# Transformer block: two FFNs, S5 and three-branch attention mixer, embedding gate

A Trainium2 kernel in Tile, and a series of changes to it. Each change is traced through the code, then its result is given.

The kernel keeps the activations `h` in SBUF as eight 128-row slices of 512 tokens and streams packed weight units through the four `raw` slots, with `unit` handing them out in call order. ScalarE, with VectorE or GpSimd, splits most float32 matmul operands into float32r parts such as `hi` and `lo`, and `mm3` sums three products in a PSUM bank of tag A, B, C or D, two slots each. While the first FFN runs, the generator `s5_constants` is advanced between its tiles and writes the S5 tables to the DRAM tile `s5d`. The mixer is a set of generators for projections, the S5 scan, compression, scores and values, interleaved by `weave` and finished by `drain`. The order of the traced reads and writes of each tile fixes the semaphores, and a pool's slots are reused once their readers are done.

## The inputs

The reference program's inputs, by name, type and shape:

~~~text
x: float32 [1, 512, 1024]
p: float32 [1, 1, 512, 256]
norm_ffn1: float32 [1, 1024]
ffn1_w1: float32 [1, 1024, 2816]
ffn1_w3: float32 [1, 1024, 2816]
ffn1_w2: float32 [1, 2816, 1024]
norm_mix: float32 [1, 1024]
w_in: float32 [1, 1024, 1816]
cmp_pe_k: float32 [1, 32, 64]
cmp_pe_v: float32 [1, 32, 64]
cmp_wk1: float32 [1, 2048, 256]
cmp_wk2: float32 [1, 256, 64]
cmp_wv1: float32 [1, 2048, 256]
cmp_wv2: float32 [1, 256, 64]
s5_a_re: float32 [1, 32, 64]
s5_a_im: float32 [1, 32, 64]
s5_log_dt: float32 [1, 32]
s5_b_re: float32 [1, 32, 64, 16]
s5_b_im: float32 [1, 32, 64, 16]
s5_c_re: float32 [1, 32, 16, 64]
s5_c_im: float32 [1, 32, 16, 64]
s5_d: float32 [1, 32, 16]
s5_w_glu: float32 [1, 512, 512]
s5_b_glu: float32 [1, 512]
w_out: float32 [1, 1024, 1024]
norm_ffn2: float32 [1, 1024]
ffn2_w1: float32 [1, 1024, 2816]
ffn2_w3: float32 [1, 1024, 2816]
ffn2_w2: float32 [1, 2816, 1024]
norm_ple: float32 [1, 1024]
w_ple_gate: float32 [1, 1024, 1024]
w_ple: float32 [1, 256, 1024]
norm_final: float32 [1024]
~~~

## The kernel

This version passes the check below. Parts that the changes do not touch are left out, as marked.

~~~python
import math
from contextlib import ExitStack
import numpy as np
import concourse.bass as bass
import concourse.tile as tile
from concourse import mybir
from concourse._compat import with_exitstack
F32 = mybir.dt.float32
FR = mybir.dt.float32r
BF = mybir.dt.bfloat16
I32 = mybir.dt.int32
AF = mybir.ActivationFunctionType
OP = mybir.AluOpType
AX = mybir.AxisListType
D_MODEL = 1024
SEQ = 512
PLE_DIM = 256
D_FF = 2816
KT = D_MODEL // 128
FT_N = D_FF // 128
CHUNKS = [range(0, 6), range(6, 12), range(12, 17), range(17, 22)]
UNIT = 1024
NEG = -1e30
MAGIC = 12582912.0
LOG2E = 1.4426950408889634
NG = 32
GC = 4
NCH = NG // GC
def _ffn_order():
    order = []
    for c, fl in enumerate(CHUNKS):
        order.append(("up", fl[0]))
        if c:
            order.append(("down", c - 1))
        order.extend(("up", f) for f in fl[1:])
    order.append(("down", len(CHUNKS) - 1))
    return order
FFN_ORDER = _ffn_order()
def _unit_widths():
    w = []
    def ffn():
        for kind, i in FFN_ORDER:
            w.extend([UNIT, UNIT] if kind == "up" else [UNIT] * len(CHUNKS[i]))
# ... lines 44 to 53 left out
UNIT_W = _unit_widths()
UNIT_OFF = np.concatenate([[0], np.cumsum(UNIT_W)]).tolist()
@with_exitstack
def block_kernel(ctx: ExitStack, tc: tile.TileContext, a: dict, out: bass.AP):
    nc = tc.nc
    V, S, G, PE = nc.vector, nc.scalar, nc.gpsimd, nc.tensor
    PS = bass.MemoryType.PSUM
    pers = ctx.enter_context(tc.tile_pool(name="pers", bufs=1))
    ring = ctx.enter_context(tc.tile_pool(name="ring", bufs=1))
    psum = ctx.enter_context(tc.tile_pool(name="psum", bufs=2, space=PS))
    dram = ctx.enter_context(tc.tile_pool(name="dram", bufs=1, space=bass.MemoryType.DRAM))
    def bank(tag, shape=(128, 512), dt=F32):
        return psum.tile(list(shape), dt, tag=tag, name="ps_" + tag)
    h = pers.tile([128, KT, SEQ], F32, name="h")
    xv = a["xT"].rearrange("(k p) t -> p k t", p=128)
    gains = pers.tile([128, 4, KT], F32, name="gains")
    nc.scalar.dma_start(gains, a["gains"])
    raws, loads = {}, {}
    def load_unit(i, q):
        w = UNIT_W[i]
        raw = ring.tile([128, UNIT], F32, tag="raw", name="raw", bufs=4)
        src = a["wpack"][128 * UNIT_OFF[i]:128 * UNIT_OFF[i + 1]].rearrange("(p c) -> p c", c=w)
        loads[i] = q.dma_start(raw[:, :w], src)
        raws[i] = raw
# ... lines 78 to 84 left out
    ident = pers.tile([128, 128], F32, name="ident")
    nc.gpsimd.dma_start(ident, a["ident"])
    identb = pers.tile([128, 128], BF, name="identb")
    G.tensor_copy(identb, ident)
    ones = pers.tile([128, 128], F32, name="ones")
    G.memset(ones, 1.0)
    def mm(o, lhsT, rhs, start, stop, **kw):
        PE.matmul(o, lhsT, rhs, start=start, stop=stop, **kw)
    unit_i = [0]
    def unit(raw_only=False, keep=None, sub=None):
        i = unit_i[0]
        unit_i[0] += 1
        w = UNIT_W[i]
        if i not in raws:
            load_unit(i, nc.scalar)
        raw = raws.pop(i)
        if raw_only:
            return raw
        pool, n = (keep, 5) if keep else (ring, 3)
        hi = pool.tile([128, UNIT], FR, tag="hi", name="hi", bufs=n)
        lo = pool.tile([128, UNIT], FR, tag="lo", name="lo", bufs=n)
        for c in ((slice(0, 512), slice(512, w)) if i == 0 else (slice(0, w),)):
            S.copy(hi[:, c], raw[:, c])
            (sub or V).tensor_tensor(lo[:, c], raw[:, c], hi[:, c].bitcast(F32), OP.subtract)
        return hi, lo
    def mm3(o, wh, wl, xh, xl, first, last):
        mm(o, wh, xh, first, False)
        mm(o, wh, xl, False, False)
        mm(o, wl, xh, False, last)
    xpool = ctx.enter_context(tc.tile_pool(name="xpool", bufs=1))
    npool = ctx.enter_context(tc.tile_pool(name="npool", bufs=1))
    class Norm:
        def __init__(self, gi, split=True):
            self.gi = gi
            self.split = split
            if split:
                self.xh = xpool.tile([128, KT, SEQ], FR, tag="xh", name="xh")
                self.xl = xpool.tile([128, KT, SEQ], FR, tag="xl", name="xl")
            self.acc = npool.tile([128, SEQ], F32, tag="acc", name="acc", bufs=1)
        def split_k(self, k):
            g = gains[:, self.gi, k:k + 1]
            S.activation(self.xh[:, k, :], h[:, k, :], AF.Copy, scale=g)
            V.scalar_tensor_tensor(self.xl[:, k, :], h[:, k, :], g, self.xh[:, k, :].bitcast(F32),
                                   OP.mult, OP.subtract)
        def square(self, k, adder):
            if k == 0:
                S.activation(self.acc, h[:, k, :], AF.Square)
            else:
                sq = npool.tile([128, SEQ], F32, tag="sq", name="sq", bufs=1)
                S.activation(sq, h[:, k, :], AF.Square)
                adder.tensor_tensor(self.acc, self.acc, sq, OP.add)
        def feed(self, k):
            if self.split:
                self.split_k(k)
            self.square(k, V)
        def finish(self):
            self.ri, pb = rsqrt_rows([self.acc], 4)
            self.rb = npool.tile([128, SEQ], F32, tag="rb", name="rb", bufs=1)
            V.tensor_copy(self.rb, pb)
    def rsqrt_rows(parts, nb):
# ... lines 145 to 148 left out
        ms, ri, t = (npool.tile([128, 4], F32, tag=n, name=n, bufs=2)[:, :nb] for n in ("ms", "ri", "nt"))
# ... lines 150 to 154 left out
        dg = npool.tile([128, 4, 128], F32, tag="dg", name="dg")[:, :nb]
# ... lines 156 to 160 left out
    def dump_h():
        for k in range(KT):
            nc.sync.dma_start(out.rearrange("(k p) t -> p k t", p=128)[:, k, :], h[:, k, :])
    negh = pers.tile([128, 4], F32, name="negh")
    G.memset(negh, -0.5)
    def ffn(nrm, done, bg=None, first=None):
        wait = next(bg) if bg else None
        with tc.tile_pool(name="ffn", bufs=2, reuse_waits="tile") as fp:
            hid = {}
            def up(f):
# ... lines 171 to 179 left out
                t1 = fp.tile([128, SEQ], F32, tag="t1", name="t1")
                V.tensor_tensor(t1, z[0], nrm.rb, OP.mult)
                S.activation(t1, t1, AF.Silu)
                t3 = fp.tile([128, SEQ], F32, tag="t3", name="t3")
                V.tensor_tensor(t3, z[1], nrm.rb, OP.mult)
                V.tensor_tensor(t3, t1, t3, OP.mult)
                hh = fp.tile([128, SEQ], FR, tag="hh", name="hh", bufs=8)
                hl = fp.tile([128, SEQ], FR, tag="hl", name="hl", bufs=8)
# ... lines 188 to 204 left out
            for kind, i in FFN_ORDER:
                if kind == "up":
                    up(i)
                    for _ in range(2):
                        if wait is not None and i >= wait:
                            wait = next(bg, None)
                else:
                    down(CHUNKS[i], i == len(CHUNKS) - 1)
    s5d = dram.tile([128, NG, 512], F32, tag="s5d", name="s5d")
    fd, md, gd, cd, sd = (s5d[:, :, i:j] for i, j in ((0, 128), (128, 256), (256, 384), (384, 448), (448, 512)))
    r8 = pers.tile([128, NG], F32, name="r8")
    def s5_constants(sp):
        yield 3
        if True:
            def t32(name, n=1):
                return sp.tile([128, n, NG], F32, name=name) if n > 1 else sp.tile([128, NG], F32, name=name)
            def late(dst, src):
                with tc.issue_after(loads[7].ins):
                    nc.scalar.dma_start(dst, src)
            prm = t32("prm", 3)
            late(prm, a["s5_prm"])
            bx = sp.tile([128, 2, NG, 16], F32, tag="bx", name="bx")
            late(bx, a["s5_b"])
            cx = sp.tile([128, 2, NG, 16], F32, name="cx")
            late(cx, a["s5_c"])
            dk = sp.tile([16, NG], F32, name="dk")
            late(dk, a["s5_dT"])
            sgn = sp.tile([128, 2], F32, name="sgn")
# ... lines 233 to 235 left out
            def exp(dst, src, w):
                xc, kk, f, p = (sp.tile([128, w], F32, tag=f"ex{i}", name=f"ex{i}") for i in range(4))
                ii = sp.tile([128, w], I32, tag="exi", name="exi")
# ... lines 239 to 250 left out
            PI = (3.140625, 9.67502593994140625e-4, 1.50995798977e-7)
            def reduce_pi(x, k, ph, mult):
                V.tensor_scalar(k, ph, 1.0 / (mult * math.pi), MAGIC, OP.mult, OP.add)
                V.tensor_scalar(k, k, -MAGIC, None, OP.add)
                src = ph
                for c in PI:
                    V.scalar_tensor_tensor(x, k, -c * mult, src, OP.mult, OP.add)
                    src = x
# ... lines 259 to 268 left out
            J = 9
# ... lines 270 to 329 left out
            b2 = sp.tile([128, 2, NG, 16], F32, name="b2")
            bt = sp.tile([128, NG, 16], F32, tag="bt", name="bt")
            def bc(t):
                return t[:, :, None].to_broadcast([128, NG, 16])
            V.tensor_tensor(b2[:, 0], bx[:, 0], bc(qr), OP.mult)
            V.tensor_tensor(bt, bx[:, 1], bc(qs), OP.mult)
            V.tensor_tensor(b2[:, 0], b2[:, 0], bt, OP.add)
            V.tensor_tensor(b2[:, 1], bx[:, 1], bc(qr), OP.mult)
            V.tensor_tensor(bt, bx[:, 0], bc(qs), OP.mult)
            V.tensor_tensor(b2[:, 1], b2[:, 1], bt, OP.subtract)
            yield 1
            psn = t32("psn", 9)
            V.tensor_scalar(psn, pi, neg, None, OP.mult)
            ft = sp.tile([128, NG, 8, 16], F32, tag="big0", name="ft")
            for s_ in range(8):
                e = 7 - s_
                G.tensor_tensor(ft[:, :, s_, :], b2[:, 0], bc(pr[:, e]), OP.mult)
                G.tensor_tensor(bt, b2[:, 1], bc(psn[:, e]), OP.mult)
                G.tensor_tensor(ft[:, :, s_, :], ft[:, :, s_, :], bt, OP.add)
            yield 7
            fs = sp.tile([128, NG, 128], F32, tag="big1", name="fs")
            for g in range(0, NG, 4):
                p = bank("D")
                for j in range(4):
                    PE.transpose(p[:, j * 128:(j + 1) * 128], ft[:, g + j].rearrange("p s i -> p (s i)"), ident)
                S.copy(fs[:, g:g + 4].rearrange("p g n -> p (g n)"), p)
                if g % 8 == 4:
                    yield 0
            nc.gpsimd.dma_start(fd, fs)
            gt = sp.tile([128, NG, 9, 16], F32, tag="big0", name="gt")
            cp = sp.tile([128, NG, 16], F32, name="cp")
            ct = sp.tile([128, NG, 16], F32, tag="bt", name="ct")
            V.tensor_scalar(cp, cx[:, 0], pos, None, OP.mult)
            for k in range(9):
                G.tensor_tensor(gt[:, :, k, :], cp, bc(pr[:, k]), OP.mult)
                G.tensor_tensor(ct, cx[:, 1], bc(pi[:, k]), OP.mult)
                G.tensor_tensor(gt[:, :, k, :], gt[:, :, k, :], ct, OP.subtract)
            nc.gpsimd.dma_start(gd, gt[:, :, 1:9, :].rearrange("p g k o -> p g (k o)"))
            yield 12
            kt = sp.tile([16, NG, 128], F32, tag="big1", name="kt")
            for g in range(0, NG, 16):
                p = bank("D")
                for c in range(4):
                    for j in range(4):
                        mm(p[32 * j:32 * j + 16, c * 128:(c + 1) * 128], b2[:, 0, g + 4 * j + c, :],
                           gt[:, g + 4 * j + c, 0:8].rearrange("p k o -> p (k o)"), True, True)
                for j in range(4):
                    S.copy(kt[:, g + 4 * j:g + 4 * j + 4].rearrange("p g n -> p (g n)"), p[32 * j:32 * j + 16])
                yield 0
            dd = sp.tile([16, NG, 16], F32, name="dd")
            V.tensor_tensor(dd, ident[:16, None, :16].to_broadcast([16, NG, 16]),
                            dk[:, :, None].to_broadcast([16, NG, 16]), OP.mult)
            V.tensor_tensor(kt[:, :, 0:16], kt[:, :, 0:16], dd, OP.add)
            zz = sp.tile([128, NG, 112], F32, tag="big0", name="zz")
            G.memset(zz, 0.0)
            for s_ in range(8):
                w = 128 - 16 * s_
                nc.gpsimd.dma_start(md[16 * s_:16 * s_ + 16, :, 16 * s_:], kt[:, :, :w])
                if s_:
                    nc.gpsimd.dma_start(md[16 * s_:16 * s_ + 16, :, :16 * s_], zz[16 * s_:16 * s_ + 16, :, :16 * s_])
            tcs = sp.tile([128, 2, NG, 64], F32, tag="big1", name="tcs")
            tc_, ts_ = tcs[:, 0], tcs[:, 1]
            w1 = sp.tile([128, NG, 32], F32, tag="bx", name="w1")
            V.memset(tc_[:, :, 0:1], 1.0)
            V.memset(ts_[:, :, 0:1], 0.0)
            for j in range(6):
                n = 1 << j
                br = cs[:, 3 + j, :, None].to_broadcast([128, NG, n])
                bi = sn[:, 3 + j, :, None].to_broadcast([128, NG, n])
                sr, si = tc_[:, :, 0:n], ts_[:, :, 0:n]
# ... lines 400 to 410 left out
    state = {}
    def feed_next(gi, split=True):
        def done(m):
            if m == 0:
                state["n"] = Norm(gi, split)
            state["n"].feed(m)
        return done
    n1 = Norm(0)
    for k in range(KT):
        n1.split_k(k)
    first = unit()
    for k in range(KT):
        n1.square(k, G)
    with tc.tile_pool(name="s5c", bufs=1, reuse_waits="tile") as sp:
        bg = s5_constants(sp)
        ffn(n1, feed_next(1), bg, first)
        for _ in bg:
            pass
    if DEBUG_STOP == "ffn1":
        dump_h()
        return
    nm = state["n"]
    ud = dram.tile([512, 8, 64], F32, tag="ud", name="ud")
    qd = dram.tile([64, 8, SEQ], F32, tag="qd", name="qd")
    kd = dram.tile([64, 4, SEQ], F32, tag="kd", name="kd")
    kcd = dram.tile([64, 2, SEQ], F32, tag="kcd", name="kcd")
    vcd = dram.tile([2, 64, SEQ], F32, tag="vcd", name="vcd")
    def mixer(ctx):
        mp = ctx.enter_context(tc.tile_pool(name="mix", bufs=1, reuse_waits="tile"))
        maskq = mp.tile([128, 128], BF, name="maskq")
        maskk = mp.tile([128, 128], BF, name="maskk")
        cmq = mp.tile([128, 4, 32], BF, name="cmq")
        cmk = mp.tile([32, SEQ], BF, name="cmk")
        for dst, n in ((maskq, "maskq"), (maskk, "maskk"), (cmq, "cmaskq"), (cmk, "cmaskk")):
            G.dma_start(dst, a[n])
        sel = mp.tile([48, 8], F32, name="sel")
        nc.scalar.dma_start(sel, a["sel"])
        orow = mp.tile([48, 3], F32, name="orow")
        nc.scalar.dma_start(orow, a["orow"])
        pe = mp.tile([128, 2, 16], F32, name="pe")
        nc.scalar.dma_start(pe, a["pe"])
        w2 = mp.tile([128, 2, 2, 64], F32, name="w2")
        nc.scalar.dma_start(w2, a["cmp_w2"])
        bglu = mp.tile([128, 4], F32, name="bglu")
        nc.scalar.dma_start(bglu, a["b_glu"])
        KA = mp.tile([128, 4, SEQ], FR, name="KA")
        KB = mp.tile([128, 4, SEQ], FR, name="KB")
        KAc = mp.tile([128, 2, 32], FR, name="KAc")
        KBc = mp.tile([128, 2, 32], FR, name="KBc")
        VL = mp.tile([128, 4, 4, 128], FR, name="VL")
        VLc = mp.tile([32, 2, 128], FR, name="VLc")
        gp1 = mp.tile([128, 4, 24], F32, name="gp1")
# ... lines 463 to 465 left out
        zero = mp.tile([128, 64], F32, name="zero")
        G.memset(zero, 0.0)
        tp = ctx.enter_context(tc.tile_pool(name="tmp", bufs=1, reuse_waits="tile"))
        s5x = ExitStack()
        s5w = s5x.enter_context(tc.tile_pool(name="s5w", bufs=2, reuse_waits="tile"))
# ... lines 471 to 474 left out
        def proj(tag="A"):
            wu = unit(sub=G)
            o = bank(tag)
            for k in range(KT):
                sl = slice(k * 128, (k + 1) * 128)
                mm3(o, wu[0][:, sl], wu[1][:, sl], nm.xh[:, k, :], nm.xl[:, k, :], k == 0, k == KT - 1)
            return o
        run = {"before": [], "now": []}
        def act(*args, **kw):
            with ExitStack() as order:
                for ins in run["before"]:
                    order.enter_context(tc.issue_after(ins.ins))
                run["now"].append(S.activation(*args, **kw))
        def new_run(table=None):
            run["before"], run["now"] = run["now"][-8:], []
            if table:
                run["before"] = [tc.keep_in_program_order(S.preload_act_table_set(table))]
        def s5_input():
            for m in range(4):
                o = proj("AD"[m % 2])
                ut = mp.tile([128, 8, 64], F32, tag="ut", name="ut", bufs=2)
# ... lines 496 to 504 left out
        cosr = mp.tile([128, SEQ], F32, name="cosr")
        sinr = mp.tile([128, SEQ], F32, name="sinr")
        ropes = []
        for i in range(2):
            raw = tp.tile([128, SEQ], F32, tag=f"r{i + 1}", name="rope")
            nc.gpsimd.dma_start(raw, a["rope"][:, i])
            ropes.append(raw)
        u8 = s5w.tile([128, NG, 64], F32, tag="u8", name="u8", bufs=1)
        def s5_in(j):
            sc = s5w.tile([128, GC, 512], F32, tag="sc", name="sc", bufs=3)
# ... lines 515 to 517 left out
            for g in range(GC):
                mm(w[:, g], sc[:, g, 0:128], u8[:, GC * j + g], True, True)
            t1, t2 = (s5w.tile([128, GC, 64], F32, tag=n, name=n) for n in ("t1", "t2"))
            V.tensor_tensor(t1, w, co, OP.mult)
# ... lines 522 to 524 left out
            vv = s5w.tile([128, GC, 64], F32, tag="vv", name="vv")
            for g in range(GC):
                V.tensor_tensor_scan(vv[:, g], r8[:, GC * j + g:GC * j + g + 1].to_broadcast([128, 64]), t1[:, g],
                                     0.0, OP.mult, OP.add)
            x1, x2 = (s5w.tile([128, GC, 64], F32, tag=n, name=n) for n in ("t1", "t2"))
# ... lines 530 to 532 left out
            xx = s5w.tile([128, GC, 64], F32, tag="xx", name="xx")
            G.memset(xx[:, :, 0:1], 0.0)
            V.tensor_tensor(xx[:, :, 1:64], x1[:, :, 0:63], x2[:, :, 0:63], OP.add)
            return sc, xx
        def s5_out(j, yc, sc, xx):
            y = bank("D", (64, GC, 128))
            for g in range(GC):
                mm(y[:, g], u8[:, GC * j + g], sc[:, g, 128:256], True, False)
                mm(y[:, g], xx[:, g], sc[:, g, 256:384], False, True)
            half = slice(64 * (j % 2), 64 * (j % 2) + 64)
            S.copy(yc[:, :, half].rearrange("c t (g o) -> c g t o", o=16), y.rearrange("c g (t o) -> c g t o", o=16))
        def s5_back(m, yc):
            p = bank("D", (128, 8, 64))
            for t in range(8):
                PE.transpose(p[:, t], yc[:, t], ident[:64, :64])
            if m < 2:
                yt = mp.tile([128, SEQ], F32, tag="ut", name="yt", bufs=2)
            else:
                yt = npool.tile([128, SEQ], F32, tag=("sq", "dg")[m - 2], name="yt", bufs=1)
            S.copy(yt, p.rearrange("p t c -> p (t c)"))
            yts.append(yt)
        yts = []
        def s5_all():
            pend = s5_in(0)
            yield
            for j in range(NCH):
                nxt = s5_in(j + 1) if j + 1 < NCH else None
                yield
                if j % 2 == 0:
                    ysb = s5w.tile([64, 8, 128], F32, tag="ysb", name="ysb", bufs=1)
# ... lines 563 to 567 left out
        def rotary(dst, tag):
# ... lines 569 to 575 left out
            a1, b1, a2, b2 = (tp.tile([128, SEQ], F32, tag=n, name=n) for n in ("r1", "rb1", "r2", "r3"))
# ... lines 577 to 585 left out
        def kq():
            yield from rotary(kd, "A")
            for b in range(4):
                kf = mp.tile([128, SEQ], F32, tag="ra", name="kf", bufs=2)
                nc.sync.dma_start(kf[0:64], kd[:, b])
                nc.sync.dma_start(kf[64:128], kd[:, b])
                S.copy(KA[:, b], kf)
                V.tensor_tensor(KB[0:64, b], kf[0:64], KA[0:64, b].bitcast(F32), OP.subtract)
            yield from rotary(qd[:, 0:4], "B")
        def cmp_kv():
            o = proj()
            ta = mp.tile([128, SEQ], F32, tag="ra", name="ra", bufs=2)
            tb = tp.tile([128, SEQ], F32, tag="rb1", name="rb1")
# ... lines 599 to 608 left out
            ta = mp.tile([128, SEQ], F32, tag="ra", name="ra", bufs=2)
# ... lines 610 to 612 left out
        def v_gates():
            wv = [unit(sub=G) for _ in range(3)]
            for b in range(4):
                o = bank("A")
                ov = o[:, :280]
                for k in range(KT):
                    wt = wv[k // 3]
                    sl = slice((k % 3) * 280, (k % 3) * 280 + 280)
                    xs = slice(b * 128, (b + 1) * 128)
                    mm(ov, nm.xh[:, k, xs], wt[0][:, sl], k == 0, False)
                    mm(ov, nm.xh[:, k, xs], wt[1][:, sl], False, False)
                    mm(ov, nm.xl[:, k, xs], wt[0][:, sl], False, k == KT - 1)
                r1 = nm.ri[:, b:b + 1]
                pv = o[:, 0:256].rearrange("p (r d) -> p r d", r=4)
# ... lines 627 to 630 left out
                yield
            act(gp1, gp1, AF.Exp)
            V.tensor_scalar(gp1, gp1, 5e35, 1.0, OP.min, OP.add)
        def compress(src, i, pss):
            ev = []
            for g in range(2):
                st = tp.tile([128, SEQ], F32, tag=f"r{g + 1}", name="cst")
                nc.sync.dma_start(st[0:64], src[:, g])
                nc.sync.dma_start(st[64:128, 0:SEQ - 1], src[:, g, 1:SEQ])
                ev.append(st.rearrange("p (j l r) -> p l j r", l=8, r=2)[:, :, :, 0])
            sp = []
            for half in range(2):
                t = tp.tile([128, SEQ], F32, tag=("rb1", "r3")[half], name="cs")
                t = t.rearrange("p (l g j) -> p l g j", l=8, g=2)
                for g in range(2):
                    G.tensor_tensor(t[:, :, g], ev[g],
                                    pe[:, i, 8 * half:8 * half + 8, None].to_broadcast([128, 8, 32]), OP.add)
                sp.append(t)
            ps = bank("D", (63, 256))
            for q in range(4):
                raw = unit(True)
                for lq in range(4):
                    l = 4 * q + lq
                    lo = l // 8
                    xs = sp[lo][:, l % 8].rearrange("p g j -> p (g j)")[:, lo:lo + 63]
                    mm(ps, xs, raw[:, lq * 256:lq * 256 + 256], l == 0, l == 15)
                yield
            pss.append(ps)
        def cmp_all():
            hkv = npool.tile([128, SEQ], F32, tag="acc", name="chid", bufs=1)[:, :252]
            hk, hv = hkv.rearrange("p (i m c) -> i p m c", i=2, m=2)[0], hkv.rearrange("p (i m c) -> i p m c", i=2, m=2)[1]
            pss = []
            yield from compress(kcd, 0, pss)
            yield from compress(vcd.rearrange("g d t -> d g t"), 1, pss)
            for ps, hid in zip(pss, (hk, hv)):
                ht = mp.tile([128, SEQ], F32, tag="ra", name="ht", bufs=2)[:63, :256]
                act(ht, ps, AF.Gelu_apprx_tanh)
                pt = bank("C", (128, 2, 63))
                for m in range(2):
                    PE.transpose(pt[:, m], ht[:, m * 128:m * 128 + 128], ident[:63, :63])
                S.copy(hid, pt)
            p = bank("D", (64, 2, 32))
            for m in range(2):
                mm(p.rearrange("p g j -> p (g j)")[:, 0:63], w2[:, 0, m], hk[:, m], m == 0, m == 1)
            p = p[:, :, 0:31]
            S.copy(KAc[0:64, :, 0:31], p)
            S.copy(KAc[64:128, :, 0:31], p)
            V.tensor_tensor(KBc[0:64, :, 0:31], p, KAc[0:64, :, 0:31].bitcast(F32), OP.subtract)
            for g in range(2):
                p = bank("D", (31, 64))
                for m in range(2):
                    mm(p, hv[:, m, 32 * g:32 * g + 31], w2[:, 1, m], m == 0, m == 1)
                S.copy(VLc[0:31, g, 0:64], p)
                V.tensor_tensor(VLc[0:31, g, 64:128], p, VLc[0:31, g, 0:64].bitcast(F32), OP.subtract)
        def glu():
            for m in range(4):
                yt = yts[m]
                act(yt, yt, AF.Gelu_apprx_tanh)
                S.copy(oh[:, m], yt)
                V.tensor_tensor(ol[:, m], yt, oh[:, m].bitcast(F32), OP.subtract)
            yield
            for m in range(4):
# ... lines 693 to 699 left out
                sg = mp.tile([128, 8, 64], F32, tag="ut", name="sg", bufs=2)
                act(sg.rearrange("p t c -> p (t c)"), o, AF.Sigmoid, bias=bglu[:, m:m + 1])
                yf = mp.tile([128, 8, 64], F32, tag="ra", name="yf", bufs=2)
# ... lines 703 to 709 left out
        def out_half(ks, done=None, sub=None):
            n = len(ks)
            for m in range(KT):
                o = bank("A")
                for j, k in enumerate(ks):
                    q = (m * n + j) % 8
                    if q == 0:
                        wu = unit(sub=sub)
                    sl = slice(q * 128, (q + 1) * 128)
                    mm3(o, wu[0][:, sl], wu[1][:, sl], oh[:, k], ol[:, k], j == 0, j == n - 1)
                V.tensor_tensor(h[:, m], h[:, m], o, OP.add)
                if done:
                    done(m)
                yield
        nmax = mp.tile([128, 4, 3, 8], F32, name="nmax")
        den = mp.tile([128, 4, 3, 8], F32, name="den")
        def scores(qb, env, pool):
            nk = (qb + 1) * 128
            tq = slice(qb * 128, (qb + 1) * 128)
            QA = pool.tile([128, 8, 128], FR, tag="QA", name="QA", bufs=2)
            QB = pool.tile([128, 8, 128], FR, tag="QB", name="QB", bufs=2)
            for hs in (slice(0, 4), slice(4, 8)):
                qf = mp.tile([128, 4, 128], F32, tag="ra", name="qf", bufs=2)
# ... lines 733 to 739 left out
            yield
            n = 4 // (qb + 1)
            for h0, br in [(h0, br) for half in range(2) for br in (1, 2) for h0 in range(4 * half, 4 * half + 4, n)]:
                if True:
                    hn = slice(h0, h0 + n)
                    s_ = bank("BC"[h0 // n % 2])[:, :n * nk].rearrange("p (h k) -> p h k", h=n)
                    for i in range(n):
                        kv = 2 * (br - 1) + (h0 + i) // 4
                        mm(s_[:, i], QA[:, h0 + i], KA[:, kv, :nk], True, False)
                        mm(s_[:, i], QB[0:64, h0 + i], KB[0:64, kv, :nk], False, False)
                        mm(s_[:, i, nk - 128:], identb, maskq, False, True)
                    mc = nmax[:, qb, br, hn]
                    dc = den[:, qb, br, hn]
                    V.tensor_reduce(mc, s_, AX.X, OP.max, negate=True)
                    for i in range(n):
                        act(s_[:, i], s_[:, i], AF.Exp, bias=mc[:, i:i + 1], accum_out=dc[:, i:i + 1])
                    yield
        def shifts():
            for qb in range(4):
                QA, QB = envs[qb]["QA"], envs[qb]["QB"]
                sc = bank("BC"[qb % 2], (128, 8, 32))
                for hd in range(8):
                    g = hd // 4
                    mm(sc[:, hd], QA[:, hd], KAc[:, g], True, False)
                    mm(sc[:, hd], QB[0:64, hd], KBc[0:64, g], False, False)
                    mm(sc[:, hd], identb, cmq[:, qb], False, True)
                mc = nmax[:, qb, 0]
                V.tensor_reduce(mc, sc, AX.X, OP.max, negate=True)
                V.tensor_scalar(mc, mc, 1e25, None, OP.min)
                ec = ap_.tile([128, 8, 32], F32, tag="ec", name="ec", bufs=2)
                V.tensor_tensor(ec, sc, mc[:, :, None].to_broadcast([128, 8, 32]), OP.add)
                act(ec, ec, AF.Exp)
                V.tensor_reduce(den[:, qb, 0], ec, AX.X, OP.add)
            V.tensor_scalar(den[:, :, 0], den[:, :, 0], 1e-30, None, OP.max)
            new_run()
            lw = mp.tile([128, SEQ], F32, tag="ra", name="lw", bufs=2)[:, :96]
            V.tensor_tensor(lw, den.rearrange("p q b h -> p (q b h)"), gp1.rearrange("p q c -> p (q c)"), OP.mult)
            act(lw, lw, AF.Ln)
            V.tensor_tensor(lw, nmax.rearrange("p q b h -> p (q b h)"), lw, OP.subtract)
            cc = mp.tile([128, SEQ], FR, tag="ra", name="cc", bufs=2)[:, :192].rearrange("p (q a c) -> p q a c", q=4, a=2)
            lw = lw.rearrange("p (q c) -> p q c", q=4)
            V.tensor_copy(cc[:, :, 0], lw)
            V.tensor_tensor(cc[:, :, 1], lw, cc[:, :, 0].bitcast(F32), OP.subtract)
            for qb in range(4):
                envs[qb]["cc"] = cc[:, qb].rearrange("p a b -> p (a b)")
        def values(qb, env):
            tq = slice(qb * 128, (qb + 1) * 128)
            QA, QB = env["QA"], env["QB"]
            ct = bank("D", (48, 128))
            PE.transpose(ct, env["cc"].bitcast(F32), ident)
            V.tensor_tensor(QB[64:112], ct[:, None, :].to_broadcast([48, 8, 128]),
                            sel[:, :, None].to_broadcast([48, 8, 128]), OP.mult)
            for g in range(2):
                hs = slice(4 * g, 4 * g + 4)
                qa = QA[:, hs].rearrange("p h q -> p (h q)")
                qbv = QB[0:112, hs].rearrange("p h q -> p (h q)")
                po = bank("D")
                blocks = [(0, 0)] + [(br, kb) for kb in range(qb + 1) for br in (1, 2)]
                for i, (br, kb) in enumerate(blocks):
                    st = bank("C")
                    if br == 0:
                        n = 32
                        mm(st[:n], KAc[:, g], qa, True, False)
                        mm(st[:n], KBc[0:112, g], qbv, False, False)
                        mm(st[:n], identb[:n, :n], cmk[:, None, tq].to_broadcast([n, 4, 128]), False, True)
                        vl = VLc[:, g]
                    else:
                        n = 128
                        kv = 2 * (br - 1) + g
                        ks = slice(kb * 128, (kb + 1) * 128)
                        mm(st, KA[:, kv, ks], qa, True, False)
                        mm(st, KB[0:112, kv, ks], qbv, False, kb < qb)
                        if kb == qb:
                            mm(st, identb, maskk[:, None, :].to_broadcast([128, 4, 128]), False, True)
                        vl = VL[:, kb, kv]
                    e = ap_.tile([128, 512], F32, tag="e", name="e", bufs=3)
                    eh = ap_.tile([128, 512], FR, tag="eh", name="eh", bufs=4)
                    act(e[:n], st[:n], AF.Exp)
                    V.tensor_copy(eh[:n], e[:n])
                    el = ap_.tile([128, 512], FR, tag="el", name="el", bufs=4)
                    (V if i % 2 else G).tensor_tensor(el[:n], e[:n], eh[:n].bitcast(F32), OP.subtract)
                    last = i == len(blocks) - 1
                    mm(po, vl, eh[:n], i == 0, False, skip_group_check=True)
                    mm(po[0:64], vl[:, 0:64], el[:n], False, last, skip_group_check=True)
                    yield
                t = ap_.tile([64, 2, 2, 128], F32, tag="pt", name="pt", bufs=1)
                S.copy(t.rearrange("p a b q -> p (a b q)"), po[64:128])
                o2 = ap_.tile([128, 2, 128], F32, tag="o2", name="o2")
                pv = po[0:64].rearrange("p (a b q) -> p a b q", a=2, b=2)
                for par in range(2):
                    V.tensor_tensor(o2[64 * par:64 * par + 64], pv[:, :, par], t[:, :, par], OP.add)
                S.copy(oh[:, 2 * g:2 * g + 2, tq], o2)
                V.tensor_tensor(ol[:, 2 * g:2 * g + 2, tq], o2, oh[:, 2 * g:2 * g + 2, tq].bitcast(F32), OP.subtract)
        def chain(*gs):
            for g in gs:
                yield from g
        def weave(*gens):
            n = max(c for _, c in gens)
            done = [0] * len(gens)
            for i in range(n):
                for j, (g, c) in enumerate(gens):
                    while done[j] * n < (i + 1) * c:
                        next(g, None)
                        done[j] += 1
        def drain(g):
            for _ in g:
                pass
        oh = xpool.tile([128, KT, SEQ], FR, tag="xh", name="oh")
        ol = xpool.tile([128, KT, SEQ], FR, tag="xl", name="ol")
# ... lines 849 to 854 left out
        new_run("exp_and_others")
        weave((s5g, 17), (sg, 34), (pg, 6))
        drain(s5g)
        drain(pg)
        drain(sg)
        s5x.close()
        ap_ = ctx.enter_context(tc.tile_pool(name="att", bufs=2, reuse_waits="tile"))
        s1, s0 = scores(1, envs[1], ap_), scores(0, envs[0], ap_)
        next(s1)
        next(s0)
        for _ in range(8):
            next(cg)
        new_run()
        next(gg)
        drain(cg)
        new_run()
        drain(gg)
        new_run("exp_and_others")
        fill = out_half(range(4, 8), sub=G)
        weave((chain(s1, s0), 12), (fill, 4))
        drain(s1)
        drain(s0)
        shifts()
        new_run("exp_and_others")
        vg = chain(*(values(qb, envs[qb]) for qb in (3, 2, 1, 0)))
        weave((vg, 48), (fill, 4))
        drain(vg)
        drain(fill)
        drain(out_half(range(4), feed_next(2)))
    with ExitStack() as mctx:
        mixer(mctx)
    if DEBUG_STOP == "mix":
        dump_h()
        return
    ffn(state["n"], feed_next(3))
    ng = state["n"]
    with tc.tile_pool(name="gate", bufs=2, reuse_waits="tile") as gp:
        pp = gp.tile([128, 2, SEQ], F32, tag="pp", name="pp", bufs=1)
        nc.scalar.dma_start(pp, a["pT"].rearrange("(k p) t -> p k t", p=128))
        ph = gp.tile([128, 2, SEQ], FR, tag="ph", name="ph", bufs=1)
        pl = gp.tile([128, 2, SEQ], FR, tag="pl", name="pl", bufs=1)
        S.copy(ph, pp)
        V.tensor_tensor(pl, pp, ph.bitcast(F32), OP.subtract)
        ple = gp.tile([128, KT, SEQ], F32, tag="ple", name="ple", bufs=1)
# ... lines 899 to 907 left out
        gf = gp.tile([128, KT], F32, tag="gf", name="gf", bufs=1)
        nc.scalar.dma_start(gf, a["gain_f"])
        acc = npool.tile([128, SEQ], F32, tag="acc", name="accf", bufs=1)
        ov = out.rearrange("(k p) t -> p k t", p=128)
        HS = SEQ // 2
        gate_w = []
        for hf in range(2):
            cs = slice(hf * HS, hf * HS + HS)
            for i in range(KT):
# ... lines 917 to 926 left out
                t = gp.tile([128, HS], F32, tag="gt", name="gt")
                V.tensor_tensor(t, o, ng.rb[:, cs], OP.mult)
                S.activation(t, t, AF.Sigmoid)
                V.tensor_tensor(t, t, ple[:, m, cs], OP.mult)
                V.tensor_tensor(h[:, m, cs], h[:, m, cs], t, OP.add)
                if i == 0:
                    S.activation(acc[:, cs], h[:, m, cs], AF.Square)
                else:
                    sq = gp.tile([128, HS], F32, tag="gsq", name="gsq")
                    S.activation(sq, h[:, m, cs], AF.Square)
                    if i < KT - 1:
                        V.tensor_tensor(acc[:, cs], acc[:, cs], sq, OP.add)
            _, pb = rsqrt_rows([acc[:, cs], sq], 2)
            for m in range(KT):
                V.scalar_tensor_tensor(ple[:, m, cs], h[:, m, cs], gf[:, m:m + 1], pb, OP.mult, OP.mult)
                if m % 2:
                    nc.sync.dma_start(ov[:, m - 1:m + 1, cs], ple[:, m - 1:m + 1, cs])
DEBUG_STOP = None
def _pack_weights(x):
    f32 = np.float32
    units = []
    def add(arr):
        units.append(np.ascontiguousarray(arr, dtype=f32).reshape(-1))
    def up_tile(w, f):
        add(w[:, f * 128:(f + 1) * 128].reshape(KT, 128, 128).transpose(1, 0, 2))
    def m_major(w, ms, ks):
        tiles = [w[k * 128:(k + 1) * 128, m * 128:(m + 1) * 128] for m in ms for k in ks]
        for i in range(0, len(tiles), 8):
            add(np.concatenate(tiles[i:i + 8], axis=1))
    def ffn(w1, w3, w2):
        for kind, i in FFN_ORDER:
            if kind == "up":
                up_tile(w1, i)
                up_tile(w3, i)
            else:
                m_major(w2, range(KT), CHUNKS[i])
    ffn(x["ffn1_w1"][0], x["ffn1_w3"][0], x["ffn1_w2"][0])
    w_in = x["w_in"][0]
    q = w_in[:, :512].reshape(D_MODEL, 8, 2, 32)
    kv = [w_in[:, 512 + 128 * i:640 + 128 * i] for i in range(6)]
    kc, vc, ks, vs, kw, vw = kv
    g = w_in[:, 1280:1304].reshape(D_MODEL, 8, 3).transpose(0, 2, 1).reshape(D_MODEL, 24)
    u = w_in[:, 1304:]
    kk = np.concatenate([ks, kw], axis=1).reshape(D_MODEL, 4, 2, 32)
    for half in range(2):
        up_tile(kk[:, :, half].reshape(D_MODEL, 128), 0)
    for pair in range(2):
        if pair:
            for m in range(4):
                up_tile(u, m)
        for half in range(2):
            up_tile(q[:, 4 * pair:4 * pair + 4, half].reshape(D_MODEL, 128), 0)
    up_tile(kc.reshape(D_MODEL, 2, 2, 32).transpose(0, 2, 1, 3).reshape(D_MODEL, 128), 0)
    up_tile(vc, 0)
    vt = np.concatenate([vs, vw, g], axis=1).reshape(KT, 128, 280).transpose(1, 0, 2)
    add(vt[:, 0:3])
    add(vt[:, 3:6])
    add(vt[:, 6:8])
    for w in (x["cmp_wk1"][0], x["cmp_wv1"][0]):
        w = w.reshape(16, 128, 256).transpose(1, 0, 2)
        for i in range(4):
            add(w[:, 4 * i:4 * i + 4])
    m_major(x["s5_w_glu"][0], range(4), range(4))
    m_major(x["w_out"][0], range(8), range(4, 8))
    m_major(x["w_out"][0], range(8), range(4))
    ffn(x["ffn2_w1"][0], x["ffn2_w3"][0], x["ffn2_w2"][0])
    m_major(x["w_ple"][0], range(8), range(2))
    m_major(x["w_ple_gate"][0], range(8), range(8))
    assert [len(t) // 128 for t in units] == UNIT_W
    return np.concatenate(units)
def _rope_tables():
    inv = np.float32(10000.0) ** (-np.arange(32, dtype=np.float32) / np.float32(32))
    ang = np.arange(SEQ, dtype=np.float32)[None, :] * inv.astype(np.float32)[:, None]
    t = np.stack([np.cos(ang.astype(np.float64)), np.sin(ang.astype(np.float64))], axis=1).astype(np.float32)
    return np.tile(t, (4, 1, 1))
def prep(x):
# ... lines 1003 to 1014 left out
    def dup(v):
        return np.concatenate([v, v], axis=0)
# ... lines 1017 to 1020 left out
    def pair(r, i):
        return c(np.stack([np.concatenate([r, i], axis=0), np.concatenate([i, r], axis=0)], axis=1))
# ... lines 1023 to 1052 left out
def kernel(**inputs):
    import concourse.bacc as bacc
    from concourse.bass_utils import run_bass_kernel_spmd
    arrays = prep(inputs)
    nc = bacc.Bacc("TRN2", target_bir_lowering=False, num_devices=1)
    aps = {n: nc.dram_tensor("in_" + n, v.shape, mybir.dt.from_np(v.dtype), kind="ExternalInput").ap()
           for n, v in arrays.items()}
    out = nc.dram_tensor("out_0", (D_MODEL, SEQ), F32, kind="ExternalOutput").ap()
    with tile.TileContext(nc, schedule_with_timeline_sim=True) as tc:
        block_kernel(tc, aps, out)
    r = run_bass_kernel_spmd(nc, [{"in_" + n: v for n, v in arrays.items()}], core_ids=[0])
    return np.ascontiguousarray(r.results[0]["out_0"].T)[None]
~~~

## The check

Each version is built for the chip and then run in the instruction-level simulator with its race detector on. The run must end, and the outputs must be finite and agree with the reference within bounds. A version can fail by a data race (a PSUM bank conflict among them), a semaphore race, a deadlock, NaN or inf, wrong values, a read of memory that it has not written, or a refusal by the build. The simulator fills memory that was never written with NaN and refuses most reads of bytes that still belong to an earlier tile. Tile gives a tile its slot at its first write; tiles of one tag take their slots in the order in which the code first writes them, while other ready work may be reordered; a deadlock over slots is found when the kernel is built.

## Change 1, to the kernel above

~~~diff
--- before.py
+++ after.py
@@ -631,7 +631,7 @@
                 yield
             act(gp1, gp1, AF.Exp)
             V.tensor_scalar(gp1, gp1, 5e35, 1.0, OP.min, OP.add)
-        def compress(src, i, pss):
+        def windows(src, i, dst):
             ev = []
             for g in range(2):
                 st = tp.tile([128, SEQ], F32, tag=f"r{g + 1}", name="cst")
@@ -639,36 +639,35 @@
                 nc.sync.dma_start(st[64:128, 0:SEQ - 1], src[:, g, 1:SEQ])
                 ev.append(st.rearrange("p (j l r) -> p l j r", l=8, r=2)[:, :, :, 0])
             sp = []
-            for half in range(2):
-                t = tp.tile([128, SEQ], F32, tag=("rb1", "r3")[half], name="cs")
+            for half, t in enumerate(dst):
                 t = t.rearrange("p (l g j) -> p l g j", l=8, g=2)
                 for g in range(2):
                     G.tensor_tensor(t[:, :, g], ev[g],
                                     pe[:, i, 8 * half:8 * half + 8, None].to_broadcast([128, 8, 32]), OP.add)
                 sp.append(t)
-            ps = bank("D", (63, 256))
-            for q in range(4):
-                raw = unit(True)
-                for lq in range(4):
-                    l = 4 * q + lq
-                    lo = l // 8
-                    xs = sp[lo][:, l % 8].rearrange("p g j -> p (g j)")[:, lo:lo + 63]
-                    mm(ps, xs, raw[:, lq * 256:lq * 256 + 256], l == 0, l == 15)
-                yield
-            pss.append(ps)
+            return sp
         def cmp_all():
-            hkv = npool.tile([128, SEQ], F32, tag="acc", name="chid", bufs=1)[:, :252]
-            hk, hv = hkv.rearrange("p (i m c) -> i p m c", i=2, m=2)[0], hkv.rearrange("p (i m c) -> i p m c", i=2, m=2)[1]
-            pss = []
-            yield from compress(kcd, 0, pss)
-            yield from compress(vcd.rearrange("g d t -> d g t"), 1, pss)
-            for ps, hid in zip(pss, (hk, hv)):
-                ht = mp.tile([128, SEQ], F32, tag="ra", name="ht", bufs=2)[:63, :256]
-                act(ht, ps, AF.Gelu_apprx_tanh)
-                pt = bank("C", (128, 2, 63))
-                for m in range(2):
-                    PE.transpose(pt[:, m], ht[:, m * 128:m * 128 + 128], ident[:63, :63])
-                S.copy(hid, pt)
+            kt = [tp.tile([128, SEQ], F32, tag=n, name="cs") for n in ("rb1", "r3")]
+            sps = windows(kcd, 0, kt), windows(vcd.rearrange("g d t -> d g t"), 1, (cosr, sinr))
+            ps = bank("D", (128, 256))
+            for l in range(16):
+                if l % 2 == 0:
+                    raw = unit(True)
+                lo, n = l // 8, 64 - l // 8
+                for i in range(2):
+                    xs = sps[i][lo][:, l % 8].rearrange("p g j -> p (g j)")[:, lo:64]
+                    w = (2 * i + l % 2) * 256
+                    mm(ps[64 * i:64 * i + n], xs, raw[:, w:w + 256], l == 0, l == 15)
+                if l % 2:
+                    yield
+            ht = mp.tile([128, SEQ], F32, tag="ra", name="ht", bufs=2)[:, :256]
+            act(ht, ps, AF.Gelu_apprx_tanh)
+            pt = bank("C", (128, 2, 128))
+            for m in range(2):
+                PE.transpose(pt[:, m], ht[:, m * 128:m * 128 + 128], ident)
+            hid = npool.tile([128, SEQ], F32, tag="acc", name="chid", bufs=1)[:, :256].rearrange("p (m c) -> p m c", m=2)
+            S.copy(hid, pt)
+            hk, hv = hid[:, :, 0:63], hid[:, :, 64:127]
             p = bank("D", (64, 2, 32))
             for m in range(2):
                 mm(p.rearrange("p g j -> p (g j)")[:, 0:63], w2[:, 0, m], hk[:, m], m == 0, m == 1)
@@ -754,8 +753,8 @@
                     for i in range(n):
                         act(s_[:, i], s_[:, i], AF.Exp, bias=mc[:, i:i + 1], accum_out=dc[:, i:i + 1])
                     yield
-        def shifts():
-            for qb in range(4):
+        def compressed(*qbs):
+            for qb in qbs:
                 QA, QB = envs[qb]["QA"], envs[qb]["QB"]
                 sc = bank("BC"[qb % 2], (128, 8, 32))
                 for hd in range(8):
@@ -770,6 +769,8 @@
                 V.tensor_tensor(ec, sc, mc[:, :, None].to_broadcast([128, 8, 32]), OP.add)
                 act(ec, ec, AF.Exp)
                 V.tensor_reduce(den[:, qb, 0], ec, AX.X, OP.add)
+                yield
+        def shifts():
             V.tensor_scalar(den[:, :, 0], den[:, :, 0], 1e-30, None, OP.max)
             new_run()
             lw = mp.tile([128, SEQ], F32, tag="ra", name="lw", bufs=2)[:, :96]
@@ -871,13 +872,13 @@
         drain(gg)
         new_run("exp_and_others")
         fill = out_half(range(4, 8), sub=G)
-        weave((chain(s1, s0), 12), (fill, 4))
-        drain(s1)
-        drain(s0)
+        sg = chain(compressed(3, 2), s1, compressed(1), s0, compressed(0))
+        weave((sg, 16), (fill, FILL))
+        drain(sg)
         shifts()
         new_run("exp_and_others")
         vg = chain(*(values(qb, envs[qb]) for qb in (3, 2, 1, 0)))
-        weave((vg, 48), (fill, 4))
+        weave((vg, 48), (fill, 8 - FILL))
         drain(vg)
         drain(fill)
         drain(out_half(range(4), feed_next(2)))
@@ -941,6 +942,7 @@
                 V.scalar_tensor_tensor(ple[:, m, cs], h[:, m, cs], gf[:, m:m + 1], pb, OP.mult, OP.mult)
                 if m % 2:
                     nc.sync.dma_start(ov[:, m - 1:m + 1, cs], ple[:, m - 1:m + 1, cs])
+FILL = 4
 DEBUG_STOP = None
 def _pack_weights(x):
     f32 = np.float32
@@ -982,10 +984,9 @@
     add(vt[:, 0:3])
     add(vt[:, 3:6])
     add(vt[:, 6:8])
-    for w in (x["cmp_wk1"][0], x["cmp_wv1"][0]):
-        w = w.reshape(16, 128, 256).transpose(1, 0, 2)
-        for i in range(4):
-            add(w[:, 4 * i:4 * i + 4])
+    wk, wv = (x[n][0].reshape(16, 128, 256).transpose(1, 0, 2) for n in ("cmp_wk1", "cmp_wv1"))
+    for i in range(8):
+        add(np.concatenate([wk[:, 2 * i:2 * i + 2], wv[:, 2 * i:2 * i + 2]], axis=1))
     m_major(x["s5_w_glu"][0], range(4), range(4))
     m_major(x["w_out"][0], range(8), range(4, 8))
     m_major(x["w_out"][0], range(8), range(4))
~~~

The change compresses keys and values together in one `ps` bank with repacked weights, builds the value windows in `cosr` and `sinr`, and turns the compressed scores into a woven generator. Two things are to be checked: whether every `rotary` read of `cosr` and `sinr` precedes the writes by `windows`, and whether the two accumulation groups in `ps` stay independent and take matching slices of `raw`.

`windows` is called only in `cmp_all`, ahead of the first `unit(True)`. `unit` counts in call order, and `_pack_weights` lays the q, k, `kc`, `vc` and `vt` tiles before the compression weights. `s5g`, `pg` and `sg` are drained before the eight `next(cg)`, which match the eight yields of `cmp_all`. The `rotary` reads are traced earlier, so the `G.tensor_tensor` writes into `cosr` and `sinr` wait for them. `cmp_all` now takes `rb1` and `r3` once each.

In `ps`, keys write partitions 0 to 63 and values 64 to 127. The Trainium skill's page "PSUM — Partial Sum Buffer" limits a start to the quadrants written, so the groups are independent. For `l` below 8, `n` is 64, so rows 63 and 127 are written before `act(ht, ps, ...)`; `hk` and `hv` omit them. A unit holds two `wk` slices, then two `wv` slices, matching `w = (2 * i + l % 2) * 256`; its 1024 columns keep `UNIT_W`.

`chain` exhausts `s1` before `compressed(1)` and `s0` before `compressed(0)`, and `drain(sg)` precedes `shifts()`.

Verdict: it passes the check.

Result: the version passed the check.

## Change 2, to the kernel above

~~~diff
--- before.py
+++ after.py
@@ -535,12 +535,16 @@
             V.tensor_tensor(xx[:, :, 1:64], x1[:, :, 0:63], x2[:, :, 0:63], OP.add)
             return sc, xx
         def s5_out(j, yc, sc, xx):
-            y = bank("D", (64, GC, 128))
-            for g in range(GC):
-                mm(y[:, g], u8[:, GC * j + g], sc[:, g, 128:256], True, False)
-                mm(y[:, g], xx[:, g], sc[:, g, 256:384], False, True)
-            half = slice(64 * (j % 2), 64 * (j % 2) + 64)
-            S.copy(yc[:, :, half].rearrange("c t (g o) -> c g t o", o=16), y.rearrange("c g (t o) -> c g t o", o=16))
+            y = bank("D", (128, GC // 2, 128))
+            for i in range(GC // 2):
+                for lhs, cols, start in ((u8[:, GC * j:GC * j + GC], slice(128, 256), True),
+                                         (xx, slice(256, 384), False)):
+                    for p in range(2):
+                        g = 2 * i + p
+                        mm(y[64 * p:64 * p + 64, i], lhs[:, g], sc[:, g, cols], start, not start)
+            for p in range(2):
+                dst = yc[:, :, 64 * (j % 2):64 * (j % 2) + 64].rearrange("c t (i p o) -> p c i t o", p=2, o=16)[p]
+                S.copy(dst, y[64 * p:64 * p + 64].rearrange("c i (t o) -> c i t o", o=16))
         def s5_back(m, yc):
             p = bank("D", (128, 8, 64))
             for t in range(8):
~~~

The change makes `s5_out` place even and odd groups in the two partition halves of `y`, interleaving their matmuls, and evacuates each half with its own `S.copy`. Two things are to be checked: whether the interleaved accumulation groups of `y`, sharing one bank, keep their partial sums from each other's start, and whether `dst` puts group `2 * i + p` in the `yc` columns that `s5_back` expects.

For one `i` the matmuls run `u8` into `p` 0, `u8` into `p` 1, `xx` into `p` 0, `xx` into `p` 1. Each output has 64 partitions, so `p` 0 covers quadrants 0 and 1 and `p` 1 covers quadrants 2 and 3. The Trainium skill's page "PSUM — Partial Sum Buffer" confines a start's clearing to the bank in the quadrants written and says that only bits go, not data. The start of `p` 1 therefore leaves the open sum of `p` 0 able to accumulate. At `i` 1 the starts clear bits over columns 0 to 127 as well, but both products of each `i` 0 group are already issued, and its data stays.

`dst` splits the 64 columns as `(i p o)` with `p=2, o=16`, so an element sits at `32 * i + 16 * p + o`, which is `16 * g + o` for `g = 2 * i + p`. The removed copy used `(g o)`, the same column. Together the two copies cover 64 partitions and all 64 columns of the half chosen by `j % 2`, as the removed copy did, so two calls still fill `yc` for `s5_back`.

Verdict: it passes the check.

Result: the version passed the check.

## Change 3, on top of change 1

~~~diff
--- before.py
+++ after.py
@@ -535,12 +535,16 @@
             V.tensor_tensor(xx[:, :, 1:64], x1[:, :, 0:63], x2[:, :, 0:63], OP.add)
             return sc, xx
         def s5_out(j, yc, sc, xx):
-            y = bank("D", (64, GC, 128))
-            for g in range(GC):
-                mm(y[:, g], u8[:, GC * j + g], sc[:, g, 128:256], True, False)
-                mm(y[:, g], xx[:, g], sc[:, g, 256:384], False, True)
-            half = slice(64 * (j % 2), 64 * (j % 2) + 64)
-            S.copy(yc[:, :, half].rearrange("c t (g o) -> c g t o", o=16), y.rearrange("c g (t o) -> c g t o", o=16))
+            y = bank("D", (128, GC // 2, 128))
+            for i in range(GC // 2):
+                for lhs, cols, start in ((u8[:, GC * j:GC * j + GC], slice(128, 256), True),
+                                         (xx, slice(256, 384), False)):
+                    for p in range(2):
+                        g = 2 * i + p
+                        mm(y[64 * p:64 * p + 64, i], lhs[:, g], sc[:, g, cols], start, not start)
+            for p in range(2):
+                dst = yc[:, :, 64 * (j % 2):64 * (j % 2) + 64].rearrange("c t (i p o) -> p c i t o", p=2, o=16)[p]
+                S.copy(dst, y[64 * p:64 * p + 64].rearrange("c i (t o) -> c i t o", o=16))
         def s5_back(m, yc):
             p = bank("D", (128, 8, 64))
             for t in range(8):
~~~

The change stacks pairs of groups on partitions 0 to 63 and 64 to 127 of `y` in `s5_out`, alternating their matmuls, and copies the halves separately into `yc`. Two things are to be checked: whether the `dst` view and the `y` view agree element for element in group, time and channel, and whether a start in one half of `y` leaves the open sum in the other half intact.

`y` has shape `(128, GC // 2, 128)`, and group `2 * i + p` is written to partitions `64 * p` to `64 * p + 63`, columns `128 * i` to `128 * i + 127`. The source view splits those 128 columns as `(t o)`, 8 times by 16 channels, giving `c i t o`. The view `dst` takes `c t (i p o)` and selects one `p`, which also leaves `c i t o`, at column `32 * i + 16 * p + o` of the half chosen by `j % 2`. That is 16 columns per group in ascending group order, the layout of `(g o)` in the version it starts from. Four groups fill all 64 columns once.

Within one `i`, both `u8` products carry the start and both `xx` products follow without it. A start clears written-bits only in the 32-partition quadrants of its output: 0 and 1 for `p` 0, 2 and 3 for `p` 1. Each `xx` product finds its own bits set and adds. The next `i` starts after both sums are closed, and clearing bits leaves their data for `S.copy`.

Verdict: it passes the check.

Result: the version passed the check.
